# A change to a kernel

A Trainium2 kernel in raw Bass. Each change is traced through the code before it is run; then its result is given, and at the end why.

## The inputs

From the reference program:

~~~python
D_MODEL = 1024
BATCH = 1
SEQ = 256
DEPTH = 2
DEC_BATCH = 8
DEC_SEQ = 1
PAST_LEN = 256
PAGE_SIZE = 128
N_HEADS = 4
HEAD_DIM = 64
V_DIM = 2 * HEAD_DIM
QK_W = N_HEADS * 2 * HEAD_DIM
ATTN_W = N_HEADS * V_DIM
POOL_WINDOWS = (2, 4, 8, 16)
N_POOL_GROUPS = len(POOL_WINDOWS)
POOL_W = D_MODEL // 2
POOL_GROUP_W = POOL_W // N_POOL_GROUPS
POOL_BUF = max(POOL_WINDOWS) - 1
N_BRANCH = 2
IN_COLS = 2 * QK_W + ATTN_W + POOL_W + N_BRANCH * D_MODEL
N_BUCKETS = 32
MAX_DISTANCE = 128
D_FF = 2816
N_EXPERTS = 8
TOP_K = 2
D_EXPERT = 3584
N_DENSE = (DEPTH + 1) // 2
N_MOE = DEPTH // 2
Q_BLOCK = 128
EPS = 1e-6
kernel_name = "hybrid_diffattn_pool_gated_decoder_step"
F32 = jnp.float32
_drawn_inputs = setup_inputs
def setup_inputs(seed: int = 0) -> dict:
    key = jax.random.key(seed)
    ks = iter(jax.random.split(key, 40))
    def nrm(shape, scale):
        return jax.random.normal(next(ks), shape, F32) * scale
    n_pages = PAST_LEN // PAGE_SIZE
    n_used = DEC_BATCH * n_pages
    n_phys = n_used + max(1, n_used // 4)
    perm = jax.random.permutation(next(ks), n_phys)
    page_table = perm[:n_used].reshape(DEC_BATCH, n_pages).astype(jnp.int32)
    D = D_MODEL
    return {
        "x_prompt": nrm((BATCH, SEQ, D), 1.0),
        "x_sample": nrm((DEC_BATCH, DEC_SEQ, D), 1.0),
        "c_prompt": nrm((BATCH, D), 1.0),
        "c_sample": nrm((DEC_BATCH, D), 1.0),
        "cache_k": nrm((DEPTH, n_phys, PAGE_SIZE, N_HEADS, 2, HEAD_DIM), 1.0),
        "cache_v": nrm((DEPTH, n_phys, PAGE_SIZE, N_HEADS, V_DIM), 1.0),
        "state_pool": nrm((DEPTH, DEC_BATCH, POOL_BUF, POOL_W), 1.0),
        "page_table": page_table,
        "rel_bias": nrm((N_BUCKETS, N_HEADS), 0.5),
        "w_ada": nrm((DEPTH, D, 6 * D), 0.5 * D ** -0.5),
        "b_ada": nrm((DEPTH, 6 * D), 0.02),
        "g_mix": 1.0 + nrm((DEPTH, D), 0.02),
        "g_ffn": 1.0 + nrm((DEPTH, D), 0.02),
        "w_in": nrm((DEPTH, D, IN_COLS), D ** -0.5),
        "q_norm": 1.0 + nrm((DEPTH, 2, HEAD_DIM), 0.02),
        "k_norm": 1.0 + nrm((DEPTH, 2, HEAD_DIM), 0.02),
        "diff_lambda": nrm((DEPTH, 4, HEAD_DIM), 0.1),
        "subln": 1.0 + nrm((DEPTH, V_DIM), 0.02),
        "w_pool": nrm((DEPTH, N_POOL_GROUPS, POOL_GROUP_W, POOL_GROUP_W), POOL_GROUP_W ** -0.5),
        "pool_scale": 1.0 + nrm((DEPTH, POOL_W), 0.1),
        "w_branch": nrm((DEPTH, ATTN_W + POOL_W, D), (ATTN_W) ** -0.5),
        "w_out": nrm((DEPTH, D, D), D ** -0.5),
        "w_ff_gate": nrm((N_DENSE, D, D_FF), D ** -0.5),
        "w_ff_up": nrm((N_DENSE, D, D_FF), D ** -0.5),
        "w_ff_down": nrm((N_DENSE, D_FF, D), D_FF ** -0.5),
        "w_router": nrm((N_MOE, D, N_EXPERTS), D ** -0.5),
        "w_exp_gate": nrm((N_MOE, N_EXPERTS, D, D_EXPERT), D ** -0.5),
        "w_exp_up": nrm((N_MOE, N_EXPERTS, D, D_EXPERT), D ** -0.5),
        "w_exp_down": nrm((N_MOE, N_EXPERTS, D_EXPERT, D), D_EXPERT ** -0.5),
    }
def setup_inputs(seed=0):
    import zlib
    import numpy as np
    out = dict(_drawn_inputs(seed))
    spreads = {}
    factors = {'g_mix': 2.958,
     'g_ffn': 4.344,
     'q_norm': 7.171,
     'k_norm': 3.015,
     'diff_lambda': 2.977,
     'subln': 6.955}
    for name, (base, spread) in spreads.items():
        noise = np.random.default_rng([zlib.crc32(name.encode()), seed]).standard_normal(out[name].shape)
        drawn = base * np.exp(spread * noise) if base else spread * noise
        out[name] = __import__('jax').numpy.asarray(drawn.astype(out[name].dtype))
    for name, factor in factors.items():
        out[name] = (out[name] * factor).astype(out[name].dtype)
    return out
~~~

## The kernel

This version passes the check below. Parts that the changes do not touch are left out, as marked.

~~~python
from collections import namedtuple
from contextlib import ExitStack
import numpy as np
import concourse.bass as bass
from concourse import mybir
F32 = mybir.dt.float32
I32 = mybir.dt.int32
ALU = mybir.AluOpType
ACT = mybir.ActivationFunctionType
AX = mybir.AxisListType
P = 128
LAYERS = 2
D = 1024
DC = D // P
S = 256
# ... lines 16 to 21 left out
ZC = 16
GC = 16
# ... lines 24 to 27 left out
PAGES = 2
PHYS = 20
PAST = PAGE * PAGES
# ... lines 31 to 42 left out
RING = 18
ERING = 2 * DC + BODY
EXTRA = ERING - RING
# ... lines 46 to 50 left out
_SIZES = [("ident", 128), ("ones", 128), ("halves", 128), ("before", 128), ("onehot_w", WL), ("onehot_s", PAST + 1),
          ("comb_a", 32), ("comb_b", 32), ("slot", CAP), ("slot_col", TILES), ("first", 8), ("valid", 3), ("inv", 64), ("pick", NS * P)]
# ... lines 53 to 60 left out
    half = BUCKETS // 2
# ... lines 62 to 64 left out
def constants():
# ... lines 66 to 89 left out
    put("first", np.tile(np.arange(8, 0, -1), (P, 1)))
# ... lines 91 to 95 left out
    for g, w_ in enumerate(WINDOWS):
# ... lines 97 to 101 left out
        self.engine, self.sem, self.n = engine, sem, 0
# ... lines 103 to 106 left out
def build(nc, A, O, const_in):
    ctx = ExitStack()
    with ctx:
# ... lines 110 to 115 left out
        ring = sb("ring", [P, RING, DC, P])
# ... lines 117 to 139 left out
        table = sb("table", [1, NS * PAGES], I32)
        AREA = 21600
        area = sb("area", [P, AREA])
        def layout(parts, at=0):
# ... lines 144 to 153 left out
            assert at <= AREA, at
# ... lines 155 to 157 left out
        ident, ones, halves, before = const("ident"), const("ones"), const("halves"), const("before")
# ... lines 159 to 163 left out
        ATT = layout([("q_raw", [P, H, T]), ("qz", [P, 2, H, S]), ("q_s", [P, H, NS]), ("kT", [P, H, T]),
                      ("vT", [P, H, T]), ("u_ext", [P, H, BUF + S]), ("u_s", [P, H, NS]), ("u_last", [P, H, 23]),
                      ("yT", [P, H, T]), ("gate", [P, GC, T]), ("v_tok", [P, 2, 512]), ("k_tok", [P, 2, 512]),
# ... lines 167 to 173 left out
                  sq[:, :, :].rearrange("p a b -> p (a b)")[:, 0:2048].rearrange("p (b n) -> p b n", b=4)]
        o_sq = ATT["prob"].rearrange("p a b -> p (a b)")[:, 0:2 * T].rearrange("p (a b) -> p a b", a=2)
        scr_a = sq[:, :, :].rearrange("p a b -> p (a b)")[:, 0:4 * 271].rearrange("p (g t) -> p g t", g=4)
        scr_b = sq[:, :, :].rearrange("p a b -> p (a b)")[:, 4 * 271:7 * 271].rearrange("p (g t) -> p g t", g=3)
        FFN = layout([("extra", [P, EXTRA, D]), ("silu", [P, BODY, T]), ("act", [P, BODY, T]), ("fT", [P, DC, T]),
                      ("h_tok", [P, 3, D]), ("h_got", [P, TILES, DC * 32]), ("y", [P, TILES, S]), ("got", [P, 3, CAP]),
                      ("put", [P, TILES, T]), ("silu_tok", [P, TILES, SLICE]), ("act_tok", [P, TILES, SLICE]),
                      ("actT", [P, 2, TILES, SLICE]), ("wt_wide", [P, T]), ("rankT", [E, T]), ("wtT", [E, T]),
                      ("logit", [P, 3, E]), ("rank", [P, 3, E]), ("sel", [P, 4, E]), ("wt", [P, 3, E]),
                      ("one", [P, 3, E]), ("two", [P, 3, E]), ("key", [P, 3, E]), ("max", [P, 3, 4]),
                      ("most", [P, 1]), ("tmp_s", [P, DC, NS])])
        flat = {n: FFN[n].rearrange("p a b -> p (a b)") for n in ("fT", "silu", "act", "h_tok")}
        hT_flat, sq_flat, xT_flat = (v[:, :, :].rearrange("p a b -> p (a b)") for v in (hT, sq, xT))
        x_tok = flat["fT"][:, 0:2 * D].rearrange("p (i d) -> p i d", i=2)
        x_tok_s = flat["silu"][0:NS, 0:D]
        gate_tok = flat["act"][:, 0:D]
        gate_tok_s = flat["h_tok"][0:NS, 2 * D:3 * D]
        picked = [[v[:, i * D:(i + 1) * D] for i in range(2)] + [flat["h_tok"][0:NS, j * D:(j + 1) * D]]
                  for j, v in enumerate((hT_flat, sq_flat))]
        h_in = xT_flat[:, 0:TILES * S].rearrange("p (t n) -> p t n", t=TILES)
        h_got = [FFN["h_got"], xT_flat[:, TILES * S:2 * TILES * S].rearrange("p (t n) -> p t n", t=TILES)]
        all_cmb = FFN["h_tok"].rearrange("p a b -> p (a b)")[:, 0:E * T].rearrange("p (e n) -> p e n", e=E)
        y_out = layout([("y_out", [P, 3, D])])["y_out"]
        most_i = sb("most_i", [P, 1], I32)
        extra = FFN["extra"]
        def slot(s):
            if s < RING:
                return ring[:, s, :, :]
            return extra[:, s - RING, :].rearrange("p (c n) -> p c n", c=DC)
        def wide(s):
            if s < RING:
                return ring[:, s, :, :].rearrange("p c n -> p (c n)")
            return extra[:, s - RING, :]
        def run(s, n):
# ... lines 208 to 213 stand in the diff
        y_rows = nc.dram_tensor("y_rows", [E * CAP, D], F32, kind="Internal").ap()
        q_rows = nc.dram_tensor("q_rows", [LAYERS * NS, 512], F32, kind="Internal").ap()
        bias_dram = nc.dram_tensor("bias_rows", [P, H * WL], F32, kind="Internal").ap()
        names = """sq_added q_kept q_low_in q_high_in inputs_in vectors_in tokens_in rest_in tok_mm tok_out c_in pages_used
                 silu_c c_mm c_out x_mm x_out vec_mm vec_out wide_ready bias_mm bias_out bias_wrote lam_exp state_mm
                 state_out mod_out square_out sum_mm root_out h_ready z_out gate_out qk_square qk_sum_mm qk_root
                 qk_ready qs_mm ks_ready raw_ready v_mm v_out k_mm k_out vs_mm vs_out score_mm score_out top_ready
                 exp_out a_ready a_mm aT_out av_mm o_out raw_s_mm raw_s_out top_s_ready exp_s_out prob_s_ready a_s_mm
                 a_s_out o_s_out o_square o_sum_mm o_root o_ready d_ready pool_mm y_ready branch_out x_new silu_out
                 act_out y_mm y_added route_mm logits_out sel_ready rank_mm routed h_got_mm h_got_out put_y_mm
                 final_mm final_out stored dve_step kv_used v_turned eps_set h_scaled pb_mm pb_out w_pool_in pooled
                 exp_two v_out_u got_ready gu_used d_used gu_mm silu_e act_e turned y_out put_ready routing_mm
                 wide_out turn_mm turn_out all_up_mm all_act_raw all_y_mm all_added all_cmb_mm all_cmb h_put
                 h_in_ready y_stored y_kept y_got scaled gate_mm gate_tok_out out_stored""".split()
        s = namedtuple("Semaphores", names)(*[sem(name) for name in names])
        page_in = [sem(f"page_in_{i}") for i in range(ERING)]
        kv_in = [sem(f"kv_in_{i}") for i in range(KV_RING)]
        block = ctx.enter_context(nc.Block())
        VECTORS = 16 * 7
# ... lines 233 to 251 stand in the diff
                    yield ada_page(l, n)
# ... lines 253 to 269 stand in the diff
                at = 0
                for n in FF_GROUPS:
                    for j in range(at, at + n):
                        yield ("gate", l, j), cols(A["w_ff_gate"][0], j)
                        yield ("up", l, j), cols(A["w_ff_up"][0], j)
                    for j in range(at, at + n):
                        yield ("down", l, j), A["w_ff_down"][0][j * P:(j + 1) * P, :].rearrange("p (c n) -> p c n", c=DC)
                    at += n
        stream = [page for l in range(LAYERS) for page in layer_pages(l)]
        number = {key: n for n, (key, _) in enumerate(stream)}
# ... lines 280 to 290 stand in the diff
            F = FFN
            step(dve.memset(F["logit"], 0.0))
            step(dve.memset(F["sel"][:, 3, :], 0.0))
            dve.wait_ge(s.route_mm, 1)
            step(dve.tensor_copy(F["logit"][:, 0:2, :], bank[6][:, 0:2 * E].rearrange("p (i e) -> p i e", i=2)))
            step(dve.tensor_copy(F["logit"][0:NS, 2, :], bank[6][0:NS, 2 * E:3 * E]))
            logit, key, m = F["logit"], F["key"], F["max"]
            order = const("first").unsqueeze(1).broadcast_to([P, 3, E])
            def at(j):
                return m[:, :, j:j + 1]
            def choose(j, one):
                step(dve.tensor_reduce(at(j), logit, AX.X, ALU.max))
                step(dve.tensor_tensor(key, logit, at(j).to_broadcast([P, 3, E]), ALU.is_equal))
                step(dve.tensor_tensor(key, key, order, ALU.mult))
                step(dve.tensor_reduce(at(2), key, AX.X, ALU.max))
                step(dve.tensor_tensor(one, key, at(2).to_broadcast([P, 3, E]), ALU.is_equal))
            choose(0, F["one"])
            step(dve.scalar_tensor_tensor(out=logit, in0=F["one"], scalar=-3.0e38, in1=logit, op0=ALU.mult, op1=ALU.add))
            choose(1, F["two"])
            valid = const("valid").unsqueeze(2)
            step(dve.tensor_tensor(F["sel"][:, 0:3, :], F["one"], F["two"], ALU.add))
            dve.tensor_tensor(F["sel"][:, 0:3, :], F["sel"][:, 0:3, :], valid.to_broadcast([P, 3, E]), ALU.mult).then_inc(s.sel_ready, 1)
            step(dve.tensor_tensor(at(2), at(1), at(0), ALU.subtract))
            dve.tensor_copy(at(3), at(2)).then_inc(s.logits_out, 1)
            dve.wait_ge(s.sel_ready, 1)
            dve.wait_ge(s.rank_mm, 1)
            step(dve.tensor_copy(F["rank"], bank[7][:, 0:3 * E].rearrange("p (i e) -> p i e", i=3)))
            step(dve.tensor_reduce(F["most"], bank[7][:, 3 * E:4 * E], AX.X, ALU.max))
            dve.tensor_copy(most_i[:, :], F["most"]).then_inc(s.routed, 1)
            for i in range(3):
                dve.tensor_scalar(F["got"][:, i, :], const("slot"), F["rank"][:, i, 0:1], F["sel"][:, i, 0:1],
                                  ALU.is_equal, ALU.mult).then_inc(s.got_ready, 1)
            step(dve.tensor_scalar(key, order, -float(T), float(E * T), ALU.mult, ALU.add))
            step(dve.tensor_tensor(key, key, F["rank"], ALU.add))
            for j, one in enumerate((F["one"], F["two"])):
                step(dve.tensor_tensor(F["wt"], key, one, ALU.mult))
# ... lines 327 to 334 left out
            step(dve.tensor_scalar(key, order, -float(CAP), float(E * CAP), ALU.mult, ALU.add))
            step(dve.tensor_tensor(key, key, F["wt"], ALU.add))
            for j, one in enumerate((F["one"], F["two"])):
                step(dve.tensor_tensor(F["wt"], key, one, ALU.mult))
# ... lines 339 to 347 left out
            step(dve.tensor_tensor(key, F["two"], at(1).to_broadcast([P, 3, E]), ALU.mult))
            step(dve.tensor_tensor(F["wt"], F["wt"], key, ALU.add))
# ... lines 350 to 373 left out
            with dve.If(most < CAP + 1):
                for m_ in range(TURNS):
# ... lines 376 to 389 left out
                    if m_ == 0:
                        for dst, src in ((F["rankT"], bank[7]), (F["wtT"], bank[5])):
                            dve.wait_ge(s.turn_mm, 1)
                            dve.tensor_copy(dst, src[0:E, 0:T]).then_inc(s.turn_out, 1)
# ... lines 394 to 416 left out
            with dve.Else():
# ... lines 418 to 420 left out
                for dst, src in ((F["rankT"], bank[7]), (F["wtT"], bank[5])):
                    dve.wait_ge(s.turn_mm, 1)
                    dve.tensor_copy(dst, src[0:E, 0:T]).then_inc(s.turn_out, 1)
# ... lines 424 to 428 left out
                    with dve.Fori(0, BODIES) as b:
                        n = e * BODIES + b
                        for c in range(BODY):
                            dve.wait_ge(s.silu_e, n * BODY + (c + 1))
                            if c < BODY - 1:
                                dve.wait_ge(s.all_up_mm, n * (BODY - 1) + (c + 1))
                            else:
                                dve.wait_ge(s.gu_used, n * DC + DC)
                            dve.tensor_tensor(act_t[:, c, :], bank[2 + c % 2][:, 0:T], silu[:, c, :], ALU.mult).then_inc(s.all_act_raw, 1)
                            dve.wait_ge(s.all_act_raw, n * BODY + (c + 1))
                            dve.tensor_tensor(act_t[:, c, :], act_t[:, c, :], all_cmb[:, bass.ds(e, 1), :].rearrange("p e n -> p (e n)"),
                                              ALU.mult).then_inc(s.act_e, 1)
                        for j in range(DC):
                            if j < DC - 1:
                                dve.wait_ge(s.all_y_mm, n * (DC - 1) + (j + 1))
                            else:
                                dve.wait_ge(s.d_used, n * BODY + BODY)
                            dve.tensor_tensor(f[:, j, :], bank[4 + j % 4][:, 0:T], f[:, j, :], ALU.add).then_inc(s.all_added, 1)
                        dve.wait_ge(s.all_added, n * DC + DC)
                add_f(f)
                dve.wait_ge(s.x_new, 4 * DC)
                dve.sem_inc(s.y_kept, 1)
                for i in range(3):
                    rows = min(P, T - i * P)
                    for half in range(2):
                        dve.wait_ge(s.final_mm, 2 * i + half + 1)
                        r = dve.tensor_copy(y_out[0:rows, i, half * 512:(half + 1) * 512], bank[2 * i + half][0:rows, :])
                        if i == 0:
                            step(r)
                        elif i == 1:
                            r.then_inc(s.final_out, 2)
                        else:
                            r.then_inc(s.final_out, 2)
        @block.sync
# ... lines 463 to 470 stand in the diff
                if not cached:
                    sp.wait_ge(s.inputs_in, INPUTS)
                    cached = [sp.value_load(table[0:1, i:i + 1], min_val=0, max_val=PHYS - 1) for i in range(NS * PAGES)]
                for j in range(PAGES):
                    sp.dma_start(wide(n % RING)[:, 512 * j:512 * j + 512],
                                 A["cache_v"][key[1]][bass.ds(cached[PAGES * key[2] + j], 1)].rearrange(
                                     "o p h e -> (o p) (h e)")).then_inc(page_in[n % RING], 16)
            def gate_up_pages(m):
                e, b = m // BODIES, m % BODIES
                for r in range(DC):
                    for half, w in ((0, A["w_exp_gate"]), (1, A["w_exp_up"])):
                        at = eslot[2 * r + half]
# ... lines 483 to 489 stand in the diff
                e, b = m // BODIES, m % BODIES
                rows = A["w_exp_down"][0, e, b * WIDE:(b + 1) * WIDE, :].rearrange("(p i) d -> p (i d)", i=BODY)
                for i in range(0, BODY, 2):
                    n = min(2, BODY - i)
                    at = eslot[2 * DC + i]
                    if m:
                        sp.wait_ge(s.d_used, BODY * (m - 1) + i + n)
                    elif at < RING:
                        sp.wait_ge(s.pages_used, STRAIGHT - RING + 2 * DC + i + n)
                    else:
                        sp.wait_ge(s.x_new, 3 * DC)
                        sp.wait_ge(s.pooled, LAYERS)
                    sp.dma_start(run(at, n), rows[:, i * D:(i + n) * D]).then_inc(page_in[at], 16)
            for m in range(TURNS):
                gate_up_pages(m)
                if m:
                    down_pages(m - 1)
            down_pages(TURNS - 1)
            for half in range(2):
                n = slice(512 * half, 512 * half + 512)
                sp.wait_ge(s.final_out, 2 * half + 2)
                sp.dma_start(O[0][0].rearrange("(i p) d -> p i d", p=P)[:, :, n], y_out[:, 0:2, n]).then_inc(s.out_stored, 16)
            sp.wait_ge(s.final_out, 8)
            sp.dma_start(O[1].rearrange("b t d -> (b t) d"), y_out[0:NS, 2, :]).then_inc(s.out_stored, 16)
            sp.wait_ge(s.out_stored, 16 * 3)
        @block.gpsimd
        def _(pool):
            rows = PRO["vec_a"], PRO["vec_b"]
            for dst, src in (
                    (rows[0][0:96, :], A["b_ada"].rearrange("l (j p) -> (l j) p", p=P)),
                    (rows[0][96:112, :], A["g_mix"].rearrange("l (j p) -> (l j) p", p=P)),
                    (rows[1][0:16, :], A["g_ffn"].rearrange("l (j p) -> (l j) p", p=P)),
                    (rows[1][16:24, :], A["pool_scale"].rearrange("l (j p) -> (l j) p", p=P)),
                    (rows[1][24:26, :], A["subln"]),
                    (rows[1][26:28, :], A["q_norm"].rearrange("l m d -> l (m d)")),
                    (rows[1][28:30, :], A["k_norm"].rearrange("l m d -> l (m d)"))):
                pool.dma_start(dst, src).then_inc(s.vectors_in, 16)
            for dst, src in (
                    (PRO["rb"][0:BUCKETS, :], A["rel_bias"]),
                    (PRO["lam_in"].rearrange("p a b d -> p (a b d)"), A["diff_lambda"].rearrange("l a d -> (l a d)").partition_broadcast(P)),
                    (PRO["state_in"], A["state_pool"].rearrange("l b r c -> (b r) l c")),
                    (table[:, :], A["page_table"].rearrange("(a b) j -> a (b j)", a=1))):
                pool.dma_start(dst, src).then_inc(s.inputs_in, 16)
            pool.dma_start(w_route[:, :, :], A["w_router"][0].rearrange("(c p) e -> p c e", p=P)).then_inc(s.inputs_in, 16)
            pool.wait_ge(s.inputs_in, INPUTS)
            page = [pool.value_load(table[0:1, i:i + 1], min_val=0, max_val=PHYS - 1) for i in range(NS * PAGES)]
            stores = 0
            for l in range(LAYERS):
                for b in range(NS):
                    pool.dma_start(O[7][l, b:b + 1, 0:BUF - 1, :], A["state_pool"][l, b:b + 1, 1:BUF, :]).then_inc(s.stored, 16)
# ... lines 540 to 546 left out
            for l in range(LAYERS):
# ... lines 548 to 550 left out
                pool.dma_start(w_pool[:, :, :], A["w_pool"][l].rearrange("g c e -> c g e")).then_inc(s.w_pool_in, 16)
# ... lines 552 to 555 left out
                def load(src, i, n):
                    if n >= KV_RING:
                        pool.wait_ge(s.kv_used, n - KV_RING + 1)
                    pool.dma_start(ATT["kv"][:, n % KV_RING, :], src).then_inc(kv_in[n % KV_RING], 16)
                for i in range(NS * PAGES):
# ... lines 561 to 567 left out
                    load(A["cache_k"][l][bass.ds(page[i], 1)].rearrange("o p h m d -> (o p) (h m d)"), i, n)
# ... lines 569 to 573 left out
                for dst, src in (
# ... lines 575 to 580 left out
                    pool.dma_start(dst, src).then_inc(s.stored, 16)
# ... lines 582 to 607 left out
        def _(act):
            act.dma_start(PRO["c_tok"][0:1, :], A["c_prompt"]).then_inc(s.c_in, 16)
            act.dma_start(PRO["c_tok"][1:NC, :], A["c_sample"]).then_inc(s.c_in, 16)
            act.dma_start(cst[:, 0:2 * P], const_in[:, 0:2 * P]).then_inc(s.c_in, 16)
            act.dma_start(PRO["x_tok"], A["x_prompt"][0].rearrange("(i p) d -> p i d", p=P)).then_inc(s.tokens_in, 16)
            act.dma_start(PRO["xs_tok"], A["x_sample"].rearrange("b t d -> (b t) d")).then_inc(s.tokens_in, 16)
# ... lines 614 to 639 left out
            for l in range(LAYERS):
# ... lines 641 to 644 left out
                def square_qk(i):
                    act.wait_ge(s.z_out, ZC * l + i + 1)
# ... lines 647 to 688 left out
                for g in range(GC):
# ... lines 690 to 695 left out
                    act.wait_ge(s.pages_used, used_up("z", l, 16 + g))
# ... lines 697 to 727 left out
                if l == 0:
                    touch(ACT.Silu)
                    k = 0
                    for n in FF_GROUPS:
                        for c in range(n):
                            act.wait_ge(s.pages_used, used_up("gate", 0, k))
# ... lines 734 to 778 left out
                        for m in range(TURNS):
                            e, b = m // BODIES, m % BODIES
                            for t in range(TILES):
                                if t < TILES - 1:
                                    act.wait_ge(s.gu_mm, (TILES - 1) * m + t + 1)
                                else:
                                    act.wait_ge(s.gu_used, DC * (m + 1))
                                act.activation(FFN["silu_tok"][:, t, :], bank[t][:, 0:SLICE], ACT.Silu).then_inc(s.silu_e, 1)
                            if b == 0 and e:
                                read_y(e - 1)
                                store_y(e - 1)
                            if b == 1 and e < E - 1:
                                load_h(e + 1)
                            if m == 1:
                                for half in range(2):
                                    act.wait_ge(s.gate_mm, half + 1)
                                    act.copy(gate_tok[:, 512 * half:512 * half + 512], bank[5 + half][:, :]).then_inc(s.gate_tok_out, 1)
                            if m == 2:
                                for half in range(2):
                                    act.wait_ge(s.gate_mm, 2 + half + 1)
                                    act.copy(gate_tok_s[:, 512 * half:512 * half + 512], bank[5 + half][0:NS, :]).then_inc(s.gate_tok_out, 1)
                            if b == 1 and e == E - 1:
                                act.wait_ge(s.y_stored, 64 * (E - 1))
                                act.sem_inc(s.y_kept, 1)
                                act.wait_ge(s.routing_mm, 1)
                                act.copy(FFN["wt_wide"], bank[6][:, 0:T]).then_inc(s.wide_out, 1)
                        read_y(E - 1)
                    with act.Else():
                        with act.Fori(0, TURNS) as n:
                            for c in range(BODY):
                                act.wait_ge(s.gu_mm, n * BODY + (c + 1))
                                act.activation(FFN["silu"][:, c, :], bank[c % 2][:, 0:T], ACT.Silu).then_inc(s.silu_e, 1)
        @block.tensor
        def _(pe):
            used = [0]
# ... lines 814 to 821 stand in the diff
                    if ready is not None:
                        pe.wait_ge(s.h_ready, ready + c + 1)
                    mm = pe.matmul(out, w[:, c, :], x[:, c, :], start=(c == 0), stop=(c == DC - 1))
                mm.then_inc(s.pages_used, 1)
            def modulation(l, n, b):
                half, r = n // DC % 2, n % DC
                w = page("ada", l, n)
                for g in range(4):
                    mm = pe.matmul(bank[b][32 * g:32 * g + 32, half * S:(half + 1) * S].rearrange("p (c n) -> p c n", c=DC),
                                   cT[:, r, :], w[:, :, 32 * g:32 * g + 32],
                                   start=(r == 0), stop=(r == DC - 1), skip_group_check=True)
                mm.then_inc(s.pages_used, 1)
            pe.wait_ge(s.c_in, 16 * 3)
            pe.wait_ge(s.silu_c, 1)
            for c in range(DC):
                t = pe.transpose(bank[1][:, NC * c:NC * c + NC], PRO["c_act"][:, c * P:(c + 1) * P], ident[0:NC, 0:NC])
            t.then_inc(s.c_mm, 1)
            pe.wait_ge(s.c_out, 1)
            for n in range(4):
                modulation(0, n, 0)
            pe.wait_ge(s.tokens_in, 16 * 2)
            for c in range(DC):
                if c >= 4:
                    pe.wait_ge(s.x_out, c - 3)
                for i in range(2):
                    pe.transpose(bank[2 + c % 4][:, i * P:(i + 1) * P], PRO["x_tok"][:, i, c * P:(c + 1) * P], ident)
                pe.transpose(bank[2 + c % 4][:, S:T], PRO["xs_tok"][:, c * P:(c + 1) * P], ident[0:NS, 0:NS]).then_inc(s.x_mm, 1)
            for n in range(4, 8):
                modulation(0, n, 0)
            pe.wait_ge(s.vectors_in, VECTORS)
            pe.transpose(bank[6][:, 0:112], PRO["vec_a"], ident[0:112, 0:112])
            pe.transpose(bank[6][:, 112:142], PRO["vec_b"], ident[0:30, 0:30]).then_inc(s.vec_mm, 1)
            def sums(n):
                if n % 2:
                    pe.wait_ge(s.sq_added, n // 2 + 1)
# ... lines 857 to 887 left out
            for l in range(LAYERS):
# ... lines 889 to 894 left out
                def z(i):
                    if i < 16:
# ... lines 897 to 899 left out
                        if i >= 4:
                            pe.wait_ge(s.z_out, ZC * l + i - 3)
                    else:
                        b = 2 + i % 2
                        if i >= 18:
                            pe.wait_ge(s.gate_out, GC * l + i - 17)
                        else:
                            pe.wait_ge(s.z_out, ZC * l + i - 3)
# ... lines 908 to 912 left out
                    mm.then_inc(s.pages_used, 1)
                def by_tokens(b, src, i):
                    for h in range(H):
                        t = pe.transpose(bank[b][:, h * P:(h + 1) * P], src[:, h, i * P:(i + 1) * P], ident)
# ... lines 917 to 926 left out
                def turn(h):
# ... lines 928 to 934 left out
                    for at, (i, kb) in enumerate(((0, 0), (1, 0), (1, 1))):
# ... lines 936 to 943 left out
                def values(b):
                    if b == 0:
                        pe.wait_ge(s.a_s_out, l + 1)
                        pe.wait_ge(s.score_out, 8 * l + 7)
                    if b == 4:
                        pe.wait_ge(s.score_out, 8 * l + 8)
                    w = page("v", l, b).rearrange("p c n -> p (c n)")
                    for j in range(PAGES):
                        for g in range(4):
                            mm = pe.matmul(bank[4 + b // 4][32 * g:32 * g + 32, (b % 4) * P:(b % 4 + 1) * P].rearrange(
                                               "p (h n) -> p h n", h=H),
                                           ATT["a_s"][:, 32 * j:32 * j + 32],
                                           w[:, 512 * j:512 * j + 512].rearrange("p (h e) -> p h e", h=H)[:, :, 32 * g:32 * g + 32],
                                           start=(j == 0), stop=(j == PAGES - 1), skip_group_check=True)
                    mm.then_inc(s.pages_used, 1)
# ... lines 959 to 967 left out
                for i in range(16):
                    z(i)
                    for n in later_ada(l, i):
# ... lines 971 to 985 left out
                for i in range(16, ZC + GC):
                    z(i)
                    if i in (16, 17):
                        if i == 16:
                            pe.wait_ge(s.z_out, ZC * (l + 1))
                        pe.wait_ge(s.mod_out, 3 * l + i - 14)
                        by_tokens(i - 16, ATT["vT"], i - 16).then_inc(s.v_mm, 1)
                    if i == 19:
                        pe.wait_ge(s.v_out, 2 * l + 1)
                        for h in range(H):
                            t = pe.transpose(bank[0][0:NS, h * P:(h + 1) * P], ATT["vT"][:, h, S:T], ident)
                        t.then_inc(s.vs_mm, 1)
                        pe.wait_ge(s.v_out, 2 * l + 2)
                        pe.wait_ge(s.v_out_u, l + 1)
                        for g in range(H):
                            t = pe.transpose(bank[1][0:23, g * P:(g + 1) * P], ATT["u_last"][:, g, :], ident)
                        t.then_inc(s.vs_mm, 1)
                    if 20 <= i < 28:
                        score(i - 20)
                    if i == 23:
                        pe.wait_ge(s.raw_ready, NS * (l + 1))
                        for j in range(PAGES):
                            pe.transpose(bank[6][0:64, j * P:(j + 1) * P], ATT["raw_s"][:, j, :], ident)
                        pe.matmul(bank[6][0:64, PAST:PAST + 1], ATT["new_d"].rearrange("p a b -> p (a b)"), ones[0:NS, 0:1],
                                  start=True, stop=True).then_inc(s.raw_s_mm, 1)
                    if i == 24:
                        by_tokens(7, ATT["kT"], 0).then_inc(s.k_mm, 1)
                    if i == 26:
                        pe.wait_ge(s.raw_s_out, l + 1)
                        by_tokens(6, ATT["kT"], 1).then_inc(s.k_mm, 1)
                        pe.wait_ge(s.prob_s_ready, l + 1)
                        pe.wait_ge(s.k_out, 2 * l + 1)
                        for j in range(PAGES):
                            pe.matmul(bank[7][:, 32 * j:32 * j + 32], ATT["prob_s"][:, j * P:(j + 1) * P], comb_m[:, :],
                                      start=True, stop=True)
                        pe.matmul(bank[7][:, 64:96], ATT["new_wide"], comb_m[:, :], start=True, stop=True).then_inc(s.a_s_mm, 1)
                    if i in (24, 26, 28, 30):
# ... lines 1023 to 1031 stand in the diff
                    pe.wait_ge(s.o_square, 4 * l + h + 1)
                    if h >= 2:
                        pe.wait_ge(s.o_root, 4 * l + h - 1)
                    pe.matmul(bank[h % 2][:, 0:T], ones, o_sq[:, h % 2, :], start=True, stop=True).then_inc(s.o_sum_mm, 1)
                pe.wait_ge(s.gate_out, GC * (l + 1))
                pe.wait_ge(s.y_ready, 4 * (l + 1))
                branch = []
                for j in range(8):
                    if j >= 2:
                        pe.wait_ge(s.pb_out, 8 * l + j - 1)
                    branch.append(page("branch", l, j))
                    for c in range(H):
                        mm = pe.matmul(bank[2 + j % 2][:, 0:T], branch[j][:, H + c, :], ATT["yT"][:, c, :],
                                       start=(c == 0), stop=(c == H - 1))
                    mm.then_inc(s.pb_mm, 1)
                    if j == 1:
                        pe.wait_ge(s.o_out, 4 * (l + 1))
                    if 1 <= j < 5:
                        sum_o(j - 1)
                pe.wait_ge(s.o_ready, 4 * (l + 1))
                pe.wait_ge(s.o_s_out, l + 1)
                for j in range(8):
                    if j >= 2:
                        pe.wait_ge(s.branch_out, 8 * l + j - 1)
                    for c in range(H):
                        mm = pe.matmul(bank[4 + j % 2][:, 0:T], branch[j][:, c, :], oT[:, c, :],
                                       start=(c == 0), stop=(c == H - 1))
                    mm.then_inc(s.pages_used, 1)
                out_bank = (0, 1, 6)
                for j in range(8):
                    if j >= 3:
                        pe.wait_ge(s.x_new, 2 * DC * l + j - 2)
                    w = page("out", l, j)
                    for c in range(DC):
                        if j == 0:
                            pe.wait_ge(s.branch_out, 8 * l + c + 1)
                        mm = pe.matmul(bank[out_bank[j % 3]][:, 0:T], w[:, c, :], hT[:, c, :], start=(c == 0), stop=(c == DC - 1))
                    mm.then_inc(s.pages_used, 1)
# ... lines 1070 to 1073 left out
                def gate_up(c, k):
                    for half, kind, read in ((0, "gate", s.silu_out), (1, "up", s.act_out)):
                        if c >= 2 or k:
                            pe.wait_ge(read, k + max(c - 1, 0))
                        column(bank[2 * half + c % 2][:, 0:T], page(kind, l, k + c), hT, 2 * DC * l + DC if k + c == 0 else None)
                def full_down(n, k, adds):
                    downs = [page("down", l, k + c) for c in range(n)]
                    for j in range(DC):
                        if j >= 3 or adds:
                            pe.wait_ge(s.y_added, adds + max(j - 2, 0))
                        for c in range(n):
# ... lines 1085 to 1088 left out
                            if j == DC - 1:
                                mm.then_inc(s.pages_used, 1)
                        if j < DC - 1:
                            mm.then_inc(s.y_mm, 1)
                if l == 0:
                    k = 0
                    for i, n in enumerate(FF_GROUPS):
# ... lines 1096 to 1131 left out
            def turn_routing():
                for src, dst in ((FFN["rank"], bank[7]), (FFN["wt"], bank[5])):
                    for i in range(3):
                        rows = min(P, T - i * P)
                        t = pe.transpose(dst[0:E, i * P:i * P + rows], src[0:rows, i, :], ident[0:rows, 0:rows])
# ... lines 1137 to 1167 left out
            def gate_up_turn(m):
# ... lines 1169 to 1172 left out
                for r in range(DC):
                    at = eslot[2 * r]
                    pe.wait_ge(page_in[at], landed[at] + 16 * (m + 1))
                    pe.wait_ge(page_in[at + 1], landed[at + 1] + 16 * (m + 1))
# ... lines 1177 to 1187 left out
            def down_turn(m):
# ... lines 1189 to 1193 left out
                for i in range(BODY):
                    at = eslot[2 * DC + i]
                    if i % 2 == 0:
                        pe.wait_ge(page_in[at], landed[at] + 16 * (m + 1))
# ... lines 1198 to 1233 left out
            with pe.Else():
# ... lines 1235 to 1241 left out
                with pe.Fori(0, E) as e:
                    with pe.Fori(0, BODIES) as b:
                        n = e * BODIES + b
                        for c in range(BODY):
                            if c >= 2:
                                pe.wait_ge(s.act_e, n * BODY + (c - 1))
                            for r in range(DC):
                                at = eslot[2 * r]
                                if c == 0:
                                    pe.wait_ge(page_in[at], n * 16 + (landed[at] + 16))
                                    pe.wait_ge(page_in[at + 1], n * 16 + (landed[at + 1] + 16))
# ... lines 1253 to 1262 left out
                        for j in range(DC):
                            if j >= 4:
                                pe.wait_ge(s.all_added, n * DC + (j - 3))
                            for i in range(BODY):
                                at = eslot[2 * DC + i]
                                if j == 0 and i % 2 == 0:
                                    pe.wait_ge(page_in[at], n * 16 + (landed[at] + 16))
# ... lines 1270 to 1285 left out
        def _(dve):
# ... lines 1287 to 1317 left out
            for l in range(LAYERS):
                dve.wait_ge(s.state_mm, l + 1)
                for g, w in enumerate(WINDOWS):
# ... lines 1321 to 1345 left out
            def read_mod(l, b, first, last, spare):
                dve.wait_ge(s.pages_used, used_up("ada", l, last))
                step(dve.transpose(spare, bank[b][:, :]))
                return dve.tensor_tensor(mod[:, first:first + 16, :], spare.rearrange("p (c n) -> p c n", c=16)[:, :, 0:NC],
                                         vecT[:, 48 * l + first:48 * l + first + 16].unsqueeze(2).broadcast_to([P, 16, NC]),
# ... lines 1351 to 1358 left out
            for l in range(LAYERS):
# ... lines 1360 to 1376 left out
                def read_z(i):
                    dve.wait_ge(s.pages_used, used_up("z", l, i))
# ... lines 1379 to 1412 left out
                def past_scores(b):
                    dve.wait_ge(s.q_low_in if b < 4 else s.q_high_in, 16 * (l + 1))
                    for j in range(PAGES):
                        n = NS * PAGES * l + b * PAGES + j
# ... lines 1417 to 1430 left out
                def pooling():
# ... lines 1432 to 1438 left out
                    for g, w in enumerate(WINDOWS):
# ... lines 1440 to 1498 left out
                for i in range(ZC):
# ... lines 1500 to 1537 left out
                for half in range(2):
                    dve.wait_ge(s.pages_used, used_up("v", l, 4 * half + 3))
# ... lines 1540 to 1558 left out
                dve.wait_ge(s.gate_out, GC * (l + 1))
# ... lines 1560 to 1567 left out
                for j in range(8):
                    dve.wait_ge(s.pages_used, used_up("branch", l, j))
# ... lines 1570 to 1573 left out
                for j in range(8):
                    dve.wait_ge(s.pages_used, used_up("out", l, j))
# ... lines 1576 to 1592 left out
                if l == 0:
                    step(dve.memset(f, 0.0))
                    k = 0
                    for i, n in enumerate(FF_GROUPS):
                        if i == 1:
                            read_mod(1, 7, 0, 15, sq[:, :, :].rearrange("p a b -> p (a b)")[:, 0:512]).then_inc(s.mod_out, 1)
                        for c in range(n):
                            dve.wait_ge(s.silu_out, k + c + 1)
                            dve.wait_ge(s.pages_used, used_up("up", 0, k + c))
# ... lines 1602 to 1604 left out
                        for j in range(DC):
                            if j < DC - 1:
                                dve.wait_ge(s.y_mm, (DC - 1) * i + j + 1)
                            else:
                                dve.wait_ge(s.pages_used, used_up("down", 0, k - 1))
# ... lines 1610 to 1616 left out
_INS = ["x_prompt", "x_sample", "c_prompt", "c_sample", "cache_k", "cache_v", "state_pool", "page_table", "rel_bias",
        "w_ada", "b_ada", "g_mix", "g_ffn", "w_in", "q_norm", "k_norm", "diff_lambda", "subln", "w_pool", "pool_scale",
        "w_branch", "w_out", "w_ff_gate", "w_ff_up", "w_ff_down", "w_router", "w_exp_gate", "w_exp_up", "w_exp_down"]
# ... lines 1620 to 1622 left out
def kernel(**inputs):
# ... lines 1624 to 1627 left out
    for name in _INS + ["constants"]:
        a = constants() if name == "constants" else np.ascontiguousarray(inputs[name])
        arrays[f"in_{name}"] = a
        given[name] = nc.dram_tensor(f"in_{name}", a.shape, mybir.dt.from_np(a.dtype), kind="ExternalInput").ap()
    outs = [nc.dram_tensor(f"out_{i}", shape, mybir.dt.from_np(np.dtype(dtype)), kind="ExternalOutput").ap()
            for i, (shape, dtype) in enumerate(_OUTS)]
# ... lines 1634 to 1636 left out
~~~

## The check

Each version is built for the chip and then run in the instruction-level simulator with its race detector on. The run must end, and the outputs must be finite and agree with the reference within bounds. A version can fail by a data race, a semaphore race, a deadlock, NaN or inf, wrong values, a read of memory that it has not written, or a refusal by the build. The simulator fills memory that was never written with NaN and refuses most reads of bytes that still belong to an earlier tile. The race detector takes semaphore waits and drains, with what follows from them, as order. Queue order serves between TensorE's matmuls and transposes, except in the row-tile case below; on another engine it does not order a compute instruction's write after an earlier compute instruction's read, whatever the distance. It also counts as data races, when nothing orders them, two engines on one PSUM bank and 32-partition quadrant, reads included; two matmuls from different row tiles of one tiling mode into one bank and quadrant; and two Pool instructions in which different Q7 cores both read or both write the same 16 partitions, the cores being counted from each operand's start partition. A wait on an engine's compute instruction covers its earlier compute instructions. Most reads of SBUF or PSUM bytes last written under another tensor's name are refused, padding included.

## Change 1, to the kernel above

~~~diff
--- before.py
+++ after.py
@@ -208,6 +208,8 @@
             if s < RING:
                 return ring[:, s:s + n, :, :].rearrange("p s c n -> p (s c n)")
             return extra[:, s - RING:s - RING + n, :].rearrange("p s n -> p (s n)")
+        def pair_cols(s):
+            return run(s, 2).rearrange("p (c n) -> p c n", c=DC)
         def pair(s):
             return ring[:, s:s + 2, :, :].rearrange("p s c n -> p s (c n)")
         h_rows = nc.dram_tensor("h_rows", [E * T, D], F32, kind="Internal").ap()
@@ -233,19 +235,20 @@
         INPUTS = 16 * 5
         DENSE_CHUNKS = FF // P
         Z_ORDER = tuple(range(8)) + tuple(range(12, 16)) + tuple(range(8, 12)) + tuple(range(16, 32))
-        V_FROM = 27
+        V_AT = (27, 29)
+        PAIRED = ("z", "branch", "out")
         SUM_BANK = (1, 3, 1, 7)
         BIAS_BANK = (6, 7, 1, 5)
         chunk_order = (0, 2, 4, 6, 1, 3, 5, 7)
         chunk_bank = (5, 6, 7, 0, 1, 2, 5, 6)
-        def cols(w, j):
-            return w[:, j * P:(j + 1) * P].rearrange("(c p) n -> p c n", p=P)
+        def cols(w, j, n=1):
+            return w[:, j * P:(j + n) * P].rearrange("(c p) n -> p c n", p=P)
         def ada_page(l, n):
             q, r = n // DC, n % DC
             return ("ada", l, n), A["w_ada"][l, r * P:(r + 1) * P, q * D:(q + 1) * D].rearrange("p (c n) -> p c n", c=DC)
         def later_ada(l, i):
             first, last = ((16, 48), (32, 48))[l]
-            return range(first + 2 * i, min(first + 2 * i + 2, last))
+            return range(first + 2 * (i - 1), min(first + 2 * (i + 1), last)) if i % 2 else range(0)
         def layer_pages(l):
             if l == 0:
                 for n in range(16):
@@ -253,17 +256,18 @@
             else:
                 for n in range(16, 32):
                     yield ada_page(l, n)
-            for i, j in enumerate(Z_ORDER):
-                yield ("z", l, i), cols(A["w_in"][l], j)
-                for n in later_ada(l, i):
+            for i in range(0, ZC + GC, 2):
+                yield ("z", l, i), cols(A["w_in"][l], Z_ORDER[i], 2)
+                yield ("z", l, i + 1), None
+                for n in later_ada(l, i + 1):
                     yield ada_page(l, n)
-                if V_FROM <= i < V_FROM + 4:
-                    for b in (2 * (i - V_FROM), 2 * (i - V_FROM) + 1):
-                        yield ("v", l, b), None
-            for j in range(8):
-                yield ("branch", l, j), cols(A["w_branch"][l], j)
-            for j in range(8):
-                yield ("out", l, j), cols(A["w_out"][l], j)
+                if i + 1 in V_AT:
+                    for b in range(4):
+                        yield ("v", l, 4 * V_AT.index(i + 1) + b), None
+            for kind, w in (("branch", A["w_branch"]), ("out", A["w_out"])):
+                for j in range(0, 8, 2):
+                    yield (kind, l, j), cols(w[l], j, 2)
+                    yield (kind, l, j + 1), None
             if l == 0:
                 for n in range(16):
                     yield ada_page(1, n)
@@ -280,11 +284,17 @@
         STRAIGHT = len(stream)
         assert STRAIGHT % 2 == 0
         landed, arrives = [0] * ERING, []
+        assert RING % 2 == 0
         for n, (key, _) in enumerate(stream):
-            landed[n % RING] += 16 * (PAGES if key[0] == "v" else 1)
-            arrives.append(landed[n % RING])
+            first = n - key[2] % 2 if key[0] in PAIRED else n
+            assert first % 2 == 0 or key[0] not in PAIRED
+            if first == n:
+                landed[n % RING] += 16 * (PAGES if key[0] == "v" else 1)
+            arrives.append((first % RING, landed[first % RING]))
         assert (STRAIGHT + 2 * DC) % 2 == 0
         eslot = [(STRAIGHT + i) % RING for i in range(RING)] + [RING + i for i in range(EXTRA)]
+        def freed(n):
+            return n + (2 if stream[n][0][0] in PAIRED and n % 2 == 0 else 1)
         def used_up(kind, l, i):
             return number[(kind, l, i)] + 1
         def experts(dve, step, f, act_t, silu, add_f):
@@ -463,8 +473,14 @@
         def _(sp):
             cached = []
             for n, (key, src) in enumerate(stream):
+                if key[0] in PAIRED:
+                    if key[2] % 2 == 0:
+                        if n >= RING:
+                            sp.wait_ge(s.pages_used, freed(n + 1 - RING))
+                        sp.dma_start(pair_cols(n % RING), src).then_inc(page_in[n % RING], 16)
+                    continue
                 if n >= RING:
-                    sp.wait_ge(s.pages_used, n - RING + 1)
+                    sp.wait_ge(s.pages_used, freed(n - RING))
                 if key[0] != "v":
                     sp.dma_start(slot(n % RING), src).then_inc(page_in[n % RING], 16)
                     continue
@@ -483,7 +499,7 @@
                         if m:
                             sp.wait_ge(s.gu_used, DC * (m - 1) + r + 1)
                         else:
-                            sp.wait_ge(s.pages_used, STRAIGHT - RING + 2 * r + half + 1)
+                            sp.wait_ge(s.pages_used, STRAIGHT - RING + 2 * r + 2)
                         sp.dma_start(wide(at)[:, 0:WIDE],
                                      w[0, e, r * P:(r + 1) * P, b * WIDE:(b + 1) * WIDE]).then_inc(page_in[at], 16)
             def down_pages(m):
@@ -814,8 +830,11 @@
             def page(kind, l, i):
                 n = used[0]
                 assert stream[n][0] == (kind, l, i)
-                pe.wait_ge(page_in[n % RING], arrives[n])
+                at, count = arrives[n]
+                pe.wait_ge(page_in[at], count)
                 used[0] += 1
+                if kind in PAIRED:
+                    return pair_cols(at)[:, :, (i % 2) * P:(i % 2 + 1) * P]
                 return slot(n % RING)
             def column(out, w, x, ready=None):
                 for c in range(DC):
@@ -1023,9 +1042,9 @@
                         turn((i - 24) // 2)
                     if i in (25, 27, 29, 31):
                         output((i - 25) // 2)
-                    if V_FROM <= i < V_FROM + 4:
-                        values(2 * (i - V_FROM))
-                        values(2 * (i - V_FROM) + 1)
+                    if i in V_AT:
+                        for b in range(4):
+                            values(4 * V_AT.index(i) + b)
                     if i >= 28:
                         pool_map(i - 28)
                 def sum_o(h):
~~~

### Trace

1. The diff, hunk by hunk.
 - `pair_cols(s)`: a [P, 8, 256] view over ring slots s and s+1.
 - `V_AT`, `PAIRED`, `cols(w, j, n)`, and `later_ada`, which yields 4 pages at odd i and none at even i.
 - `layer_pages`: z, branch and out become pairs with one source each; v pages come as four after z 27 and four after z 29.
 - `landed`/`arrives`: a pair counts once, on its first slot's semaphore. `freed(n)` is new.
 - SP: one DMA per pair, with waits through `freed`.
 - `gate_up_pages`, m = 0: wait raised to `STRAIGHT - RING + 2 * r + 2`.
 - PE `page`: waits on `page_in[at]` and returns a column slice of the pair.
 - PE: `values` is called four at a time at i = 27 and 29.

2. Shapes. `run(s, 2)` is [P, 2048] for s < 18, split as 8 × 256. The source `w[:, j*P:(j+2)*P]` under "(c p) n -> p c n" is [P, 8, 256]. Counts match. The pair needs Z_ORDER[i+1] = Z_ORDER[i]+1 for even i: (0,1)…(6,7), (12,13), (14,15), (8,9), (10,11), (16,17)…(30,31). All hold, and the last column block is 31 of IN_COLS = 4096 = 32·128. For branch and out, j = 6 reaches column 1024. In bounds.

3. Does the column slice hold the right weights? `pair_cols(at)[:, :, (i % 2) * P:(i % 2 + 1) * P]` gives column c*256 + (i%2)*128 + n, which is chunk c of page i. It is [P, 8, 128] with unit inner step. The printed users, `w[:, c, :]` in `out`, and `branch[j][:, H + c, :]` and `branch[j][:, c, :]`, take 128 contiguous columns per partition, a legal TensorE operand in SBUF. The body of `z` around its matmul is left out in part; its `pages_used` increment is printed.

4. Parity of n. Layer 0: 16 ada, so z 0 is n = 16. Each pair adds 2. `later_ada(0, 1)` = 16..19, `later_ada(0, 15)` = 44..47, i = 17 gives range(48, 48), empty, and later ones are empty too. So 32 ada in fours; v in fours. Layer 0 totals 16+32+32+8+16 = 104, then 16 ada and 66 dense pages: 186. Layer 1: 16 ada, z starts at 202; 16+32+16+8+16 = 88, where `later_ada(1, i)` runs 32..47 at i = 1, 3, 5, 7. STRAIGHT = 274, as before. Every pair starts at even n and even key index, so both asserts hold, and n % 18 is at most 16, so a pair never leaves the ring.

5. Does PE consume in stream order? The stream gives z i, z i+1, then `later_ada(l, i + 1)`. PE runs `z(i)` then `for n in later_ada(l, i)`: z 0, nothing, z 1, ada 16–19. Equal. At i = 27: z 27, then v 0–3; at 29, v 4–7; then z 30 and 31. PE calls `values(4 * V_AT.index(i) + b)`, the same order. The assert in `page` closes this at build time.

6. Page arrival. z 0 at n = 16: `landed[16]` = 16, `arrives[16]` = (16, 16), `arrives[17]` = (16, 16). One DMA increments page_in[16] by 16, the full completion, so both halves have landed. page_in[17] gets nothing and `landed[17]` stays 0, consistent. v adds 32 for two DMAs and the page waits for the sum, so an intermediate mixture cannot satisfy it. On one semaphore, the next tenant is issued only after `pages_used`, behind the PE wait; two tenants' increments do not mix.

7. Reuse of slots. Since chunk c takes 256 columns, page i reads slot s for c = 0..3 and slot s+1 for c = 4..7, so neither slot is free before both pages are used. Can a refill come early?
 - Single into former pair: old index even gives `freed` = n−16, both used; old index odd gives n−17, also both used, e.g. n = 34 waits 18, z 0 and z 1 being counts 17 and 18.
 - Pair over singles: n = 22, slots 4 and 5, waits `freed(5)` = 6, so ada 4 and 5 are both used.
 - Pair over pair: `freed(n - 17)`, odd, equals n−16, both used.
 Counts are stream positions because PE increments once per page in order; branch increments in its second j loop in order, and `full_down` per c in order. The last matmul of each page carries its increment. Closed, and the order includes the old DMA's landing, since PE waited for it.

8. Can the longer waits deadlock? A page now waits at most for count n−16. PE holds several pages at once only in branch (8) and in downs. For branch starting at n0, the last pair at n0+6 waits n0−10, all before branch. Downs have gate/up single pages in their last 18 for a group, and the lone dense tenants use `freed` = n−17 as before; the first dense pages overwrite ada and out pages consumed before. Nothing waits for a page held with it.

9. Expert phase. The last 18 pages, 256..273, are z 30, z 31, eight branch and eight out, all paired. `eslot` starts at 274 % 18 = 4, even. Gate page r, half 0 lands in the slot of page 256+2r, which its sibling also reads; the new wait 256+2r+2 covers both. The old +1 would have been early for half 0. `down_pages(0)` at i = 0: `STRAIGHT - RING + 16 + 0 + 2` = 274, both used. The second slots hold a smaller `landed`, and `landed[at + 1] + 16 * (m + 1)` uses that same number while SP increments `page_in[at]` for each half's own slot. For slot 5: its single pages counted, then +16 per turn. Consistent, in the Else loops too.

10. Values moved earlier: could a bank still hold scores? v 0–3 write bank 4, v 4–7 bank 5. `values(0)` still waits `a_s_out` and `score_out` 8l+7 at i = 27; `values(4)` waits 8l+8 at i = 29, the same points as before. Pages 2, 3 move from i = 28 to 27 and 6, 7 from 30 to 29, behind the waits of 0 and 4 in the in-order PE queue. Each b has its own columns; start at j = 0 and stop at j = 1 finish within one call, per quadrant g. A later start clears the bits of finished columns, not data, as the Trainium skill's PSUM page states. DVE reads after `used_up("v", l, 4 * half + 3)`, recomputed from `number`. The bodies of `turn` and `output` are left out; formerly `turn(2)` fell between v 1 and v 2 and nothing printed ties it to bank 4.

11. Adaptive pages delayed: does a reader wait at a point PE cannot reach? Pages 30, 31 were at i = 7 and still are; 46, 47 at i = 15 likewise, and layer 1 ends at i = 7. So the counts behind `read_mod` finish after the same z. Starts move from even i to the next odd one, only later than the bank's earlier reads. PE lines 971–985, with the bank choice, are left out.

12. Weighing. The riskiest access is a refill of half a pair while the other page still reads both slots; `freed` and the `2 * r + 2` wait close it. Arrival counts, parity, bounds and order of consumption agree. No fault was found; the remaining doubt is in left-out lines on banks. The forecast is that the version passes.

Verdict before the run: it passes the check (chance of passing: 90 in 100).

### Result

The version passed the check.

## Why change 1 passed

A near version failed with a data race:

~~~text
RaceCondition: Single-core race (core 0)
WRITE(ring) without proper synchronization with prior op READ(ring) which is PE instruction #368, but this WRITE is only synchronized with PE instructions through #367. The current op is SDMA packets on HWDGE queue of SP (qSPDynamicHW) engines 0,1,2,3,4,5,6,7,8,9,10,11,12,13,14,15 (#62 on engine 0).
Prior Instruction I-3911 :  PE Matmult wait:S[page_in_4]>=64 out=[dt.float32@bank5_set:[[512, 128], [1, 264]]] in=[dt.float32@hT_set:[[2112, 128], [1, 264]], dt.float32@ring_set+4224:[[18432, 128], [1, 128]]] start_tensor_calc=True stop_tensor_calc=False tile_size=(128, 128) tile_position=(0, 0) 
[cut]
~~~

From that version to this one:

~~~diff
--- before.py
+++ after.py
@@ -294,4 +294,6 @@
         assert (STRAIGHT + 2 * DC) % 2 == 0
         eslot = [(STRAIGHT + i) % RING for i in range(RING)] + [RING + i for i in range(EXTRA)]
+        def freed(n):
+            return n + (2 if stream[n][0][0] in PAIRED and n % 2 == 0 else 1)
         def used_up(kind, l, i):
             return number[(kind, l, i)] + 1
@@ -474,10 +476,10 @@
                 if key[0] in PAIRED:
                     if key[2] % 2 == 0:
-                        if n >= RING - 1:
-                            sp.wait_ge(s.pages_used, n + 1 - RING + 1)
+                        if n >= RING:
+                            sp.wait_ge(s.pages_used, freed(n + 1 - RING))
                         sp.dma_start(pair_cols(n % RING), src).then_inc(page_in[n % RING], 16)
                     continue
                 if n >= RING:
-                    sp.wait_ge(s.pages_used, n - RING + 1)
+                    sp.wait_ge(s.pages_used, freed(n - RING))
                 if key[0] != "v":
                     sp.dma_start(slot(n % RING), src).then_inc(page_in[n % RING], 16)
@@ -498,5 +500,5 @@
                             sp.wait_ge(s.gu_used, DC * (m - 1) + r + 1)
                         else:
-                            sp.wait_ge(s.pages_used, STRAIGHT - RING + 2 * r + half + 1)
+                            sp.wait_ge(s.pages_used, STRAIGHT - RING + 2 * r + 2)
                         sp.dma_start(wide(at)[:, 0:WIDE],
                                      w[0, e, r * P:(r + 1) * P, b * WIDE:(b + 1) * WIDE]).then_inc(page_in[at], 16)
~~~

The weak point is refilling one ring slot while half of a pair is still unread. With `pair_cols`, chunks 0 to 3 of both pages lie in the first slot and chunks 4 to 7 in the second, so neither slot is free until both pages are used. `freed` adds 2 for an even-numbered paired page, and the first expert load waits for `2 * r + 2`.

The near version waited for `n - RING + 1`. The message's read fits z 15: `ring_set+4224` is slot 4 (4096) plus 128, the odd half at chunk 0. `page_in_4>=64` is slot 4's fourth load, after pages 4, 22 and 40: the pair at 58 and 59. The writer is named only as #62 on SP's queue. Counted from zero, that fits the first load of v 0, page 76, after 48 `ada` pages and 14 z pairs; v 0 is the first single page to land on a pair's first slot. It waited for 59, which z 14 alone meets, matching synchronization only through #367. Now `freed(58)` gives 60. Pair over pair already waited correctly.

The rule comes from the code's layout and from the message: a DMA write must be ordered after every PE read of those bytes. The near version's `2 * r + half + 1` has the same gap for half 0; not run that far.

On a chip. No chip run of this version is shown, and a pass in the simulator leaves that open.

The trace in hindsight. The forecast was right. Steps 7 and 9 decided it: both pages must be used before either slot is refilled, in the stream and at the first expert load. Step 7, "Single into former pair … e.g. n = 34 waits 18", is false: n = 34 is the z 6 pair, and its 18 comes from `freed(17)`; a real single case is n = 76, waiting for 60. Step 8, "the lone dense tenants use `freed` = n−17", is false for the first one: n = 120 lands on out 6 at 102 and waits for 104, n−16. Steps 3, 10 and 11 leaned partly on left-out lines; step 8's groups rest on unprinted `FF_GROUPS`. The pass settles these under the checker.

To carry over. When two pages are loaded as one interleaved pair across two ring slots, make every later write to either slot wait until both pages are consumed, and check separately the single-page refill over the pair's first slot and the handover to the next phase.
